# A change to a kernel

A Trainium2 kernel in raw Bass. Each change is traced through the code before it is run; then its result is given, and at the end why.

## The inputs

From the reference program:

~~~python
D_MODEL = 2048
BATCH = 1
SEQ = 256
DEPTH = 2
PLE_DIM = 256
RET_WIDTH = D_MODEL // 2
RET_HEADS = 4
RET_HEAD_DIM = RET_WIDTH // RET_HEADS
RET_CHUNK = 128
RET_ROT_BASE = 10000.0
ATT_HEAD_DIM = 64
ATT_WIDTH = D_MODEL - RET_WIDTH
ATT_HEADS = ATT_WIDTH // ATT_HEAD_DIM
ATT_KV_HEADS = ATT_HEADS // 8
KV_WIDTH = ATT_KV_HEADS * ATT_HEAD_DIM
WINDOW = 128
ROPE_THETA = 10000.0
MIX_WIDTH = RET_WIDTH + ATT_WIDTH
SPLIT_SIZES = [RET_WIDTH, RET_WIDTH, RET_WIDTH, RET_WIDTH, ATT_WIDTH, KV_WIDTH, KV_WIDTH]
IN_WIDTH = sum(SPLIT_SIZES)
SPLIT_POINTS = np.cumsum(SPLIT_SIZES)[:-1].tolist()
D_FF = 5632
CONV_WIDTH = 3
LN_EPS = 1e-5
GN_EPS = 1e-6
DEEPNORM_ALPHA = (2 * DEPTH) ** 0.25
DEEPNORM_BETA = (8 * DEPTH) ** -0.25
kernel_name = "hybrid_retention_swa_sink_deepnorm"
F32 = jnp.float32
~~~

The reference program's inputs, by name, type and shape:

~~~text
x: float32 [1, 256, 2048]
p: float32 [2, 1, 256, 256]
positions: int32 [1, 256]
w_in: float32 [2, 2048, 5376]
w_out: float32 [2, 2048, 2048]
ret_norm_g: float32 [2, 1024]
ret_norm_b: float32 [2, 1024]
attn_sinks: float32 [2, 16]
ln1_g: float32 [2, 2048]
ln1_b: float32 [2, 2048]
w_ffn_up: float32 [2, 2048, 11264]
ffn_conv_w: float32 [2, 3, 11264]
ffn_conv_b: float32 [2, 11264]
w_ffn_down: float32 [2, 5632, 2048]
ln2_g: float32 [2, 2048]
ln2_b: float32 [2, 2048]
w_ple_gate: float32 [2, 2048, 2048]
b_ple_gate: float32 [2, 2048]
w_ple_proj: float32 [2, 256, 2048]
~~~

## The kernel

This version passes the check below. Parts that the changes do not touch are left out, as marked.

~~~python
from contextlib import ExitStack, contextmanager
import numpy as np
import concourse.bass as bass
from concourse import mybir
F32 = mybir.dt.float32
F32R = mybir.dt.float32r
I32 = mybir.dt.int32
ALU = mybir.AluOpType
ACT = mybir.ActivationFunctionType
AX_X = mybir.AxisListType.X
P = 128
D_MODEL, SEQ, DEPTH, PLE_DIM = 2048, 256, 2, 256
D_FF = 5632
M = SEQ // P
KD = D_MODEL // P
RET_HEADS, RET_DIM = 4, 256
RET_WIDTH = RET_HEADS * RET_DIM
ATT_HEADS, ATT_KV, ATT_DIM = 16, 2, 64
ATT_WIDTH = ATT_HEADS * ATT_DIM
RQ, RK, RV, RG, AQ = (n * RET_WIDTH for n in range(5))
AK = AQ + ATT_WIDTH
AV = AK + ATT_KV * ATT_DIM
IN_WIDTH = AV + ATT_KV * ATT_DIM
FREQS = RET_DIM // 2 + ATT_DIM // 2
ALPHA = float((2 * DEPTH) ** 0.25)
LN_EPS, GN_EPS = 1e-5, 1e-6
MASKED = -3.0e38
PANEL = 2048
RAW_SLOTS, SPLIT_SLOTS = 4, 2
BANK = 512
FF_GROUP = 4
FF_GROUPS = D_FF // P // FF_GROUP
KFF = D_FF // P
KV_PANELS = 2
IN_LOOPS, IN_BODY = AK // 1024, 8
OUT_PANELS = KD
PLE_PANELS = PLE_DIM // P
UP_BODY = 8
GATE_PANELS = KD
KV_AT = 0
# ... lines 41 to 56 stand in the diff
    def __init__(self, eng, sem):
        self.eng, self.sem, self.base, self.n = eng, sem, 0, 0
    def __call__(self, instruction):
# ... lines 60 to 63 left out
    def loop(self, count, links):
        base, first = self.base, self.n
        with self.eng.Fori(0, count) as i:
            self.base = base + i * links
# ... lines 68 to 73 stand in the diff
def angle_parts(value, lowest_bits):
    parts = []
    for bit in lowest_bits:
# ... lines 77 to 84 left out
def build(nc, a, out):
    with ExitStack() as ctx:
        def sb(name, shape, dt=F32):
            return ctx.enter_context(nc.sbuf_tensor(name, shape, dt))
        def sem(name):
            return ctx.enter_context(nc.semaphore(name))
        xt = sb("xt", [P, M, D_MODEL])
        work = sb("work", [P, KFF * SEQ])
        xT_hi = sb("xT_hi", [P, KD, SEQ], F32R)
        xT_lo = sb("xT_lo", [P, KD, SEQ], F32R)
        pT_hi = sb("pT_hi", [P, PLE_PANELS, SEQ], F32R)
        pT_lo = sb("pT_lo", [P, PLE_PANELS, SEQ], F32R)
        raw = sb("raw", [P, RAW_SLOTS, PANEL])
        w_hi = sb("w_hi", [P, SPLIT_SLOTS, PANEL], F32R)
        w_lo = sb("w_lo", [P, SPLIT_SLOTS, PANEL], F32R)
        vec = sb("vec", [P, 2, D_MODEL])
# ... lines 101 to 111 left out
        proj = work[:, 0:M * IN_WIDTH].rearrange("p (m c) -> p m c", m=M)
# ... lines 113 to 117 left out
        p_tok = scratch[:, 0:M * PLE_DIM].rearrange("p (m c) -> p m c", m=M)
# ... lines 119 to 130 left out
        ple = scratch[:, 0:4096].rearrange("p (m c) -> p m c", m=M)
        tmp = [scratch[:, 4096:5120], scratch[:, 5120:6144]]
        conv_rows = scratch[:, 4096:4608].rearrange("p (k c) -> p k c", k=4)
        conv = scratch[:, 6144:6144 + 4 * 2 * KFF].rearrange("p (k c) -> p k c", k=4)
        stats = small[:, 0:48].rearrange("p (m s) -> p m s", m=M)
        moments = small[:, 48:52].rearrange("p (m s) -> p m s", m=M)
        rstd = small[:, 52:54]
# ... lines 138 to 144 left out
        conv_group = small[:, 0:32].rearrange("p (k h c) -> p k h c", k=4, h=2)
        ps = ctx.enter_context(nc.psum_tensor("ps", [P, 8, BANK], F32))
# ... lines 147 to 149 left out
        panels_used = sem("panels_used")
# ... lines 151 to 156 left out
        ln_vec_loaded = sem("ln_vec_loaded")
        ple_vec_loaded = sem("ple_vec_loaded")
# ... lines 159 to 162 left out
        x_normed = sem("x_normed")
        transposed = sem("transposed")
        xT_hi_done = sem("xT_hi_done")
        xT_lo_done = sem("xT_lo_done")
        proj_copied = sem("proj_copied")
# ... lines 168 to 191 left out
        sums_taken = sem("sums_taken")
        ln_var = sem("ln_var")
        ln_std = sem("ln_std")
        ple_copied = sem("ple_copied")
        conv_transposed = sem("conv_transposed")
        conv_copied = sem("conv_copied")
        conv_begun = sem("conv_begun")
        conv_group_set = sem("conv_group_set")
# ... lines 200 to 206 stand in the diff
        g_hi = sem("g_hi")
        g_split = sem("g_split")
        waits_met = sem("waits_met")
        act_step = sem("act_step")
        dve_step = sem("dve_step")
        def stand_alone(eng):
            eng.sem_inc(waits_met, 1)
        block = ctx.enter_context(nc.Block())
        @block.sync
        def _(sp):
            def load(l, at, i, step, src, shape):
                s = at % RAW_SLOTS
                k, w = shape
                sp.wait_ge(panels_split, layered(l, PANELS, at + 1) + i * step)
                sp.dma_start(raw[:, s, :].rearrange("p (k w) -> p k w", k=k),
                             src.rearrange("(k p) w -> p k w", p=P)).then_inc(raw_arrived[s], 16)
            sp.dma_start(xt[:, :, :], a["x"][0].rearrange("(m p) c -> p m c", p=P)).then_inc(x_loaded, 16)
            with sp.Fori(0, DEPTH) as l:
                for n in range(KV_PANELS):
                    load(l, KV_AT + n, 0, 0, a["w_in"][l, n * 1024:(n + 1) * 1024, AK:IN_WIDTH], (8, 256))
                with sp.Fori(0, IN_LOOPS) as i:
                    for j in range(IN_BODY):
                        load(l, IN_AT + j, i, IN_BODY,
                             a["w_in"][l, (j % 4) * 512:(j % 4 + 1) * 512, bass.ds(i * 1024 + (j // 4) * 512, 512)],
                             (4, 512))
                for n in range(OUT_PANELS):
# ... lines 233 to 249 stand in the diff
        def _(pool):
            for dst, src in ((ident, "c_ident"), (band, "c_band"), (causal, "c_causal")):
                pool.dma_start(dst[:, :], a[src]).then_inc(consts_loaded, 16)
# ... lines 253 to 255 left out
                               a["positions"][0, m * P:(m + 1) * P].rearrange("(p o) -> p o", o=1)).then_inc(freq_loaded, 16)
            pool.dma_start(freq, a["c_freq"].to_broadcast([P, FREQS])).then_inc(freq_loaded, 16)
            def everywhere(dst, row, signal):
# ... lines 259 to 265 stand in the diff
                everywhere(vec[:, 0, 0:RET_WIDTH], a["ret_norm_g"][bass.ds(l, 1), :], ret_vec_loaded)
                everywhere(vec[:, 0, RET_WIDTH:], a["ret_norm_b"][bass.ds(l, 1), :], ret_vec_loaded)
                everywhere(vec[:, 1, :], a["ln1_g"][bass.ds(l, 1), :], ln_vec_loaded)
# ... lines 269 to 283 stand in the diff
        @block.scalar
        def _(act):
            link = Chain(act, act_step)
            def split(l, at, i=0, step=0):
                act.wait_ge(raw_arrived[at % RAW_SLOTS],
                            (layered(l, PANELS // RAW_SLOTS, at // RAW_SLOTS + 1) + i * (step // RAW_SLOTS)) * 16)
                act.wait_ge(panels_used, layered(l, PANELS, at + 1) + i * step)
                nc.scalar.copy(w_hi[:, at % SPLIT_SLOTS, :], raw[:, at % RAW_SLOTS, :]).then_inc(hi_split, 1)
            def used(l, n):
                return layered(l, PANELS, n + SPLIT_SLOTS)
            def take_transposed(l, first):
                for b in range(XT_BANKS):
                    act.wait_ge(transposed, layered(l, T_BANKS, first + b + 1))
                    nc.scalar.copy(xT_hi[:, 2 * b:2 * b + 2, :].rearrange("p k t -> p (k t)"),
                                   ps[:, b, :]).then_inc(xT_hi_done, 1)
            def norm_root(l, first):
                for m in range(M):
                    act.wait_ge(ln_var, layered(l, 2 * M, first + m + 1))
                    nc.scalar.activation(rstd[:, m:m + 1], rstd[:, m:m + 1], ACT.Sqrt).then_inc(ln_std, 1)
            act.sem_inc(proj_copied, 1)
            act.wait_ge(angles_reduced, 2)
            nc.scalar.activation(sine[:, :, :], angle, ACT.Sin)
            nc.scalar.activation(cosine[:, :, :], fine_k, ACT.Sin).then_inc(tables_made, 1)
# ... lines 307 to 319 stand in the diff
                            split(l, IN_AT + j + 1, i, IN_BODY)
# ... lines 321 to 327 stand in the diff
                    act.wait_ge(qk_transposed, layered(l, QK_BANKS, n + 1))
                    nc.scalar.copy(dst[n].rearrange("p c t -> p (c t)"), ps[:, n % 8, :]).then_inc(qk_copied, 1)
                def exponentials(n):
                    u, keys = n % 2, P * (1 + n // 4)
                    act.wait_ge(max_done, layered(l, UNITS, n + 1))
# ... lines 333 to 336 left out
                def take_probsT(n):
                    u, kc = n % 2, 1 + n // 4
                    act.wait_ge(probsT_done, layered(l, UNITS, n + 1))
                    for b in range(2):
                        nc.scalar.copy(
                            probsT[u][:, 2 * b:2 * b + 2, 0:kc * P],
                            ps[:, 4 + b, :].rearrange("p (h k) -> p h k", h=2)[:, :, 0:kc * P]).then_inc(probsT_copied, 1)
                def take_attention(n):
                    m, quad = n // 4, n % 4
                    act.wait_ge(att_done, layered(l, UNITS, n + 1))
# ... lines 347 to 355 left out
                for h in range(RET_HEADS):
                    act.wait_ge(ret_scores_done, layered(l, RET_HEADS, h + 1))
                    nc.scalar.copy(scoresT[h % 2][:, 256:384], ps[:, h % 2, 256:384]).then_inc(ret_cross_copied, 1)
                    act.wait_ge(ret_done, layered(l, RET_HEADS, h + 1))
                    nc.scalar.copy(ret_y[:, :, h * 256:(h + 1) * 256],
                                   ps[:, 2 + h % 2, :].rearrange("p (m c) -> p m c", m=M)).then_inc(ret_copied, 1)
                nc.scalar.activation(ret_sig, proj[:, :, RG:AQ], ACT.Sigmoid).then_inc(ret_sigmoid, 1)
                act.wait_ge(ret_var, layered(l, 1, 1))
                nc.scalar.activation(ret_rstd, ret_rstd, ACT.Sqrt).then_inc(ret_std, 1)
                for b in range(4):
                    act.wait_ge(ret_transposed, layered(l, 4, b + 1))
                    nc.scalar.copy(xT_hi[:, 2 * b:2 * b + 2, :].rearrange("p k t -> p (k t)"),
# ... lines 368 to 415 stand in the diff
            link = Chain(dve, dve_step)
            tt, ts, stt = nc.vector.tensor_tensor, nc.vector.tensor_scalar, nc.vector.scalar_tensor_tensor
            def used(l, n):
                return layered(l, PANELS, n + SPLIT_SLOTS)
            def split(l, at, i=0, step=0):
                dve.wait_ge(hi_split, layered(l, PANELS, at + 1) + i * step)
                tt(w_lo[:, at % SPLIT_SLOTS, :], raw[:, at % RAW_SLOTS, :],
                   w_hi[:, at % SPLIT_SLOTS, :].bitcast(F32), ALU.subtract).then_inc(panels_split, 1)
            def take_transposed(l, first):
                for b in range(XT_BANKS):
                    dve.wait_ge(xT_hi_done, layered(l, T_BANKS, first + b + 1))
# ... lines 427 to 452 stand in the diff
                cos = cosine[:, m, table:table + half].unsqueeze(1).to_broadcast([P, n, half])
                sin = sine[:, m, table:table + half].unsqueeze(1).to_broadcast([P, n, half])
                x1_sin = rot_a[:, 0:n * half].rearrange("p (h f) -> p h f", h=n)
# ... lines 456 to 459 left out
                link(tt(x2, x2, cos, ALU.mult))
                tt(x1, x1, x2_sin, ALU.subtract)
                link(tt(x2, x2, x1_sin, ALU.add))
# ... lines 463 to 469 stand in the diff
                last = ts(angle[:, m, :], freq, position_f[:, m:m + 1], None, ALU.mult)
            link(last)
            def turns(dst, src, turn):
# ... lines 473 to 485 left out
            link(ts(angle, angle, pi, -pi, ALU.min, ALU.max))
            link(stt(fine_k, angle, -1.0, angle, ALU.mult, ALU.max))
            ts(fine_k, fine_k, -1.0, float(np.pi / 2), ALU.mult, ALU.add).then_inc(angles_reduced, 2)
# ... lines 489 to 495 stand in the diff
                    split(l, KV_AT + n + 1)
                stand_alone(dve)
                with dve.Fori(0, IN_LOOPS) as i:
# ... lines 499 to 502 left out
                dve.wait_ge(proj_copied, layered(l, COPIES, COPIES + 1))
# ... lines 504 to 540 left out
                def take_attention(n):
                    m, quad = n // 4, n % 4
                    dve.wait_ge(att_hi, layered(l, UNITS, n + 1))
                    part = (slice(None), slice(8 + 2 * quad, 10 + 2 * quad), slice(m * P, (m + 1) * P))
# ... lines 545 to 566 left out
                ts(ret_rstd, ret_moments[:, :, :, 1], GN_EPS, None, ALU.add).then_inc(ret_var, 1)
# ... lines 568 to 579 left out
                tt(ret_y, ret_y, ret_sig, ALU.mult).then_inc(ret_gated, 1)
                for b in range(4):
                    dve.wait_ge(ret_hi, layered(l, 4, b + 1))
                    tt(xT_lo[:, 2 * b:2 * b + 2, :].rearrange("p k t -> p (k t)"), ps[:, 4 + b, :],
                       xT_hi[:, 2 * b:2 * b + 2, :].rearrange("p k t -> p (k t)").bitcast(F32),
# ... lines 585 to 699 stand in the diff
                        for j in range(4):
# ... lines 701 to 707 stand in the diff
                           [[k_twice[:, m, kv, :, :].rearrange("p e d -> p (e d)") for m in range(M)]
                            for kv in range(ATT_KV)],
                           [[proj[:, m, c * P:(c + 1) * P] for m in range(M)] for c in range(16)]]
# ... lines 711 to 721 left out
                def scores(n):
                    m, quad, u, keys = n // 4, n % 4, n % 2, P * (1 + n // 4)
                    if n >= 2:
                        pe.wait_ge(max_done, layered(l, UNITS, n - 1))
                    for c in range(2):
                        for e in range(2):
                            half = slice(64 * e, 64 * e + 64)
# ... lines 729 to 772 left out
                for h in range(RET_HEADS):
                    pe.wait_ge(ret_scores_masked, layered(l, RET_HEADS, h + 1))
                    if h >= 2:
                        pe.wait_ge(ret_copied, layered(l, RET_HEADS, h - 1))
                    s, cols = scoresT[h % 2], slice(RV + h * RET_DIM, RV + (h + 1) * RET_DIM)
# ... lines 778 to 780 left out
                    mm(y[:, 1, :], s[:, P:2 * P], proj[:, 1, cols], start=False, stop=True).then_inc(ret_done, 1)
# ... lines 782 to 784 left out
                for b in range(4):
                    for c in (0, 1):
                        for m in range(M):
                            last = transpose(ps[:, 4 + b, c * SEQ + m * P:c * SEQ + (m + 1) * P],
                                             ret_y[:, m, (2 * b + c) * P:(2 * b + c + 1) * P])
# ... lines 790 to 816 stand in the diff
                            products = []
                            for k in range(4):
                                for c in range(FF_GROUP):
                                    w = slice(k * 512 + c * P, k * 512 + (c + 1) * P)
# ... lines 821 to 845 stand in the diff
    att = np.power(f(10000.0), -np.arange(0, ATT_DIM, 2, dtype=f) / f(ATT_DIM))
    i = np.arange(P)
# ... lines 848 to 872 left out
~~~

## The check

Each version is built for the chip and then run in the instruction-level simulator with its race detector on. The run must end, and the outputs must be finite and agree with the reference within bounds. A version can fail by a data race, a semaphore race, a deadlock, NaN or inf, wrong values, a read of memory that it has not written, or a refusal by the build. The simulator fills memory that was never written with NaN and refuses most reads of bytes that still belong to an earlier tile. The race detector takes semaphore waits and drains, with what follows from them, as order. Queue order serves between TensorE's matmuls and transposes, except in the row-tile case below; on another engine it does not order a compute instruction's write after an earlier compute instruction's read, whatever the distance. It also counts as data races, when nothing orders them, two engines on one PSUM bank and 32-partition quadrant, reads included; two matmuls from different row tiles of one tiling mode into one bank and quadrant; and two Pool instructions in which different Q7 cores both read or both write the same 16 partitions, the cores being counted from each operand's start partition. A wait on an engine's compute instruction covers its earlier compute instructions. Most reads of SBUF or PSUM bytes last written under another tensor's name are refused, padding included.

## Change 1, to the kernel above

~~~diff
--- before.py
+++ after.py
@@ -41,16 +41,17 @@
 IN_AT = KV_AT + KV_PANELS
 OUT_AT = IN_AT + IN_LOOPS * IN_BODY
 PLE_AT = OUT_AT + OUT_PANELS
-UP_AT = PLE_AT + PLE_PANELS
-GATE_AT = UP_AT + FF_GROUPS * UP_BODY
-DOWN_AT = GATE_AT + GATE_PANELS
+GATE_AT = PLE_AT + PLE_PANELS
+UP_AT = GATE_AT + GATE_PANELS
+DOWN_AT = UP_AT + FF_GROUPS * UP_BODY
 PANELS = DOWN_AT + KFF
 COPIES = 2 * (1 + 2 * IN_LOOPS)
 XT_BANKS = KD // 2
 T_BANKS = 2 * XT_BANKS + 1
 QK_BANKS = 4 + 1 + 4 + 4
 UNITS = M * ATT_KV * 2
-EVACS = 3 * 8 + 0
+TAPS = 2 * FF_GROUPS
+NORMS = 4
 def layered(l, per_layer, n):
     return l * per_layer + n
 class Chain:
@@ -68,6 +69,7 @@
             yield i
             assert self.n - first == links, (self.n - first, links)
         self.base, self.n = base, first + count * links
+PLE_BANKS = (1, 2, 3, 4, 5, 6, 7, 0)
 SCALE = 160
 TWO_PI = 6283185307179586476925286766559005768394338798750 * 2 ** SCALE // 10 ** 48
 PERIODS = 4096
@@ -200,7 +202,6 @@
         gate_conv = sem("gate_conv")
         gate_sigmoid = sem("gate_sigmoid")
         up_taken = sem("up_taken")
-        gated_done = sem("gated_done")
         ple_sums = sem("ple_sums")
         ple_sigmoid = sem("ple_sigmoid")
         ple_used = sem("ple_used")
@@ -233,17 +234,17 @@
                     load(l, OUT_AT + n, 0, 0, a["w_out"][l, n * P:(n + 1) * P, :], (1, D_MODEL))
                 for n in range(PLE_PANELS):
                     load(l, PLE_AT + n, 0, 0, a["w_ple_proj"][l, n * P:(n + 1) * P, :], (1, D_MODEL))
+                for n in range(GATE_PANELS):
+                    load(l, GATE_AT + n, 0, 0, a["w_ple_gate"][l, n * P:(n + 1) * P, :], (1, D_MODEL))
                 with sp.Fori(0, FF_GROUPS) as i:
                     for j in range(UP_BODY):
                         load(l, UP_AT + j, i, UP_BODY,
                              a["w_ffn_up"][l, (j % 4) * 512:(j % 4 + 1) * 512,
                                            bass.ds(i * 512 + (j // 4) * D_FF, 512)], (4, 512))
-                for n in range(GATE_PANELS):
-                    load(l, GATE_AT + n, 0, 0, a["w_ple_gate"][l, n * P:(n + 1) * P, :], (1, D_MODEL))
                 with sp.Fori(0, KFF // 4) as i:
                     for j in range(4):
                         load(l, DOWN_AT + j, i, 4, a["w_ffn_down"][l, bass.ds(i * 512 + j * P, P), :], (1, D_MODEL))
-            sp.wait_ge(x_normed, 2 * M * DEPTH + M)
+            sp.wait_ge(x_normed, 2 * NORMS * DEPTH + NORMS)
             sp.dma_start(out[0].rearrange("(m p) c -> p m c", p=P), xt[:, :, :]).then_inc(stored, 16)
             sp.wait_ge(stored, 16)
         @block.gpsimd
@@ -259,7 +260,7 @@
                 pool.dma_start(dst, row.to_broadcast([P, row.shape[1]])).then_inc(signal, 16)
             pool.wait_ge(tables_made, 1)
             with pool.Fori(0, DEPTH) as l:
-                pool.wait_ge(x_normed, layered(l, 2 * M, M))
+                pool.wait_ge(x_normed, layered(l, 2 * NORMS, NORMS))
                 stand_alone(pool)
                 pool.dma_start(p_tok, a["p"][l, 0].rearrange("(m p) c -> p m c", p=P)).then_inc(p_loaded, 16)
                 everywhere(sinks[:, :], a["attn_sinks"][bass.ds(l, 1), :], sinks_loaded)
@@ -269,15 +270,15 @@
                 pool.wait_ge(ret_gated, layered(l, 1, 1))
                 stand_alone(pool)
                 everywhere(vec[:, 0, :], a["ln1_b"][bass.ds(l, 1), :], ln_vec_loaded)
-                pool.wait_ge(x_normed, layered(l, 2 * M, 2 * M))
-                stand_alone(pool)
-                everywhere(vec[:, 0, :], a["b_ple_gate"][bass.ds(l, 1), :], ple_vec_loaded)
-                everywhere(vec[:, 1, :], a["ln2_g"][bass.ds(l, 1), :], ln_vec_loaded)
                 for k in range(3):
                     pool.dma_start(conv_rows[0:2 * KFF, k, :],
                                    a["ffn_conv_w"][l, k].rearrange("(c f) -> c f", f=P)).then_inc(conv_loaded, 16)
                 pool.dma_start(conv_rows[0:2 * KFF, 3, :],
                                a["ffn_conv_b"][l].rearrange("(c f) -> c f", f=P)).then_inc(conv_loaded, 16)
+                pool.wait_ge(x_normed, layered(l, 2 * NORMS, 2 * NORMS))
+                stand_alone(pool)
+                everywhere(vec[:, 0, :], a["b_ple_gate"][bass.ds(l, 1), :], ple_vec_loaded)
+                everywhere(vec[:, 1, :], a["ln2_g"][bass.ds(l, 1), :], ln_vec_loaded)
                 pool.wait_ge(ple_sums, layered(l, 4, 4))
                 stand_alone(pool)
                 everywhere(vec[:, 0, :], a["ln2_b"][bass.ds(l, 1), :], ln_vec_loaded)
@@ -307,13 +308,13 @@
             with link.loop(DEPTH, 0) as l:
                 take_transposed(l, 0)
                 act.wait_ge(transposed, layered(l, T_BANKS, XT_BANKS + 1))
-                nc.scalar.copy(pT_hi[:, :, :].rearrange("p k t -> p (k t)"), ps[:, 0, :]).then_inc(xT_hi_done, 1)
+                nc.scalar.copy(pT_hi[:, :, :].rearrange("p k t -> p (k t)"), ps[:, 2, :]).then_inc(xT_hi_done, 1)
                 split(l, 0)
                 for n in range(KV_PANELS):
                     split(l, KV_AT + n + 1)
                 act.wait_ge(panels_used, used(l, IN_AT))
                 for m in range(M):
-                    nc.scalar.copy(proj[:, m, AK:IN_WIDTH], ps[:, 4 + m, 0:256]).then_inc(proj_copied, 1)
+                    nc.scalar.copy(proj[:, m, AK:IN_WIDTH], ps[:, m, 0:256]).then_inc(proj_copied, 1)
                 with act.Fori(0, IN_LOOPS) as i:
                     for half in range(2):
                         for j in range(4 * half, 4 * half + 4):
@@ -321,7 +322,7 @@
                         act.wait_ge(panels_used, used(l, IN_AT + 4 * half + 4) + i * IN_BODY)
                         for m in range(M):
                             nc.scalar.copy(proj[:, m, bass.ds(i * 1024 + half * 512, 512)],
-                                           ps[:, 2 * half + m, :]).then_inc(proj_copied, 1)
+                                           ps[:, 2 - 2 * half + m, :]).then_inc(proj_copied, 1)
                 dst = [aqT[:, 2 * n:2 * n + 2] for n in range(4)] + [akT] \
                     + [rqT[:, 2 * n:2 * n + 2] for n in range(4)] + [rkT[:, 2 * n:2 * n + 2] for n in range(4)]
                 for n in range(QK_BANKS):
@@ -368,48 +369,61 @@
                                    ps[:, 4 + b, :]).then_inc(ret_hi, 1)
                 for n in range(OUT_PANELS):
                     split(l, OUT_AT + n + 1)
+                act.wait_ge(conv_transposed, layered(l, 1, 1))
+                nc.scalar.copy(conv, ps[:, 0, 0:4 * 2 * KFF].rearrange("p (k c) -> p k c", k=4)).then_inc(conv_copied, 1)
+                split(l, PLE_AT + 1)
                 norm_root(l, 0)
-                for n in range(PLE_PANELS):
-                    split(l, PLE_AT + n + 1)
-                act.wait_ge(panels_used, used(l, UP_AT))
-                for b in range(8):
+                split(l, PLE_AT + 2)
+                act.wait_ge(panels_used, used(l, GATE_AT))
+                for b in PLE_BANKS:
                     nc.scalar.copy(ple[:, b // 4, (b % 4) * BANK:(b % 4 + 1) * BANK], ps[:, b, :]).then_inc(ple_copied, 1)
                 take_transposed(l, XT_BANKS + 1)
-                act.wait_ge(conv_transposed, layered(l, 1, 1))
-                nc.scalar.copy(conv, ps[:, 4, 0:4 * 2 * KFF].rearrange("p (k c) -> p k c", k=4)).then_inc(conv_copied, 1)
-                stand_alone(act)
-                with act.Fori(0, FF_GROUPS) as i:
-                    for half in range(2):
-                        for j in range(4 * half, 4 * half + 4):
-                            split(l, UP_AT + j + 1, i, UP_BODY)
+                for n in range(GATE_PANELS):
+                    split(l, GATE_AT + n + 1)
+                def begin_conv(half, p, i):
+                    if p < 2:
                         act.wait_ge(panels_used, used(l, UP_AT + 4 * half + 4) + i * UP_BODY)
-                        if half == 0:
-                            act.wait_ge(conv_group_set, layered(l, FF_GROUPS, 1) + i)
-                        for c in range(FF_GROUP):
+                        act.wait_ge(conv_group_set, layered(l, TAPS, half + 1) + i * 2)
+                        for c in (2 * p, 2 * p + 1):
                             if half == 0:
                                 dst = work[:, bass.ds(i * (FF_GROUP * SEQ) + c * SEQ, SEQ)]
                             else:
                                 dst = tmp[1][:, c * SEQ:(c + 1) * SEQ]
                             last = nc.scalar.activation(
-                                dst, ps[:, 2 * half + c // 2, (c % 2) * SEQ:(c % 2 + 1) * SEQ], ACT.Identity,
+                                dst, ps[:, 2 * half + p, (c % 2) * SEQ:(c % 2 + 1) * SEQ], ACT.Identity,
                                 bias=conv_group[:, 3, half, c:c + 1], scale=conv_group[:, 2, half, c:c + 1])
-                            if c % 2:
-                                last.then_inc(conv_begun, 1)
-                        if half == 0:
-                            act.wait_ge(gate_conv, layered(l, FF_GROUPS, 2) + i)
-                            stand_alone(act)
-                            nc.scalar.activation(tmp[0], work[:, bass.ds(i * (FF_GROUP * SEQ), FF_GROUP * SEQ)],
-                                                 ACT.Sigmoid).then_inc(gate_sigmoid, 1)
-                for n in range(GATE_PANELS - 1):
-                    split(l, GATE_AT + n + 1)
+                        last.then_inc(conv_begun, 1)
+                    elif p == 2 and half == 0:
+                        act.wait_ge(gate_conv, layered(l, FF_GROUPS, 2) + i)
+                        stand_alone(act)
+                        nc.scalar.activation(tmp[0], work[:, bass.ds(i * (FF_GROUP * SEQ), FF_GROUP * SEQ)],
+                                             ACT.Sigmoid).then_inc(gate_sigmoid, 1)
                 for n in range(4):
+                    split(l, UP_AT + n + 1)
                     act.wait_ge(ple_sums, layered(l, 4, n + 1))
                     nc.scalar.activation(tmp[n % 2], tmp[n % 2], ACT.Sigmoid).then_inc(ple_sigmoid, 1)
-                with act.Fori(0, KFF // 4) as i:
+                with act.Fori(0, FF_GROUPS - 1) as i:
+                    for j in range(UP_BODY):
+                        split(l, UP_AT + 4 + j + 1, i, UP_BODY)
+                        begin_conv(j // 4, j % 4, i)
+                def down_step(j, i):
+                    split(l, DOWN_AT + j, i, 4)
+                    act.wait_ge(panels_used, used(l, DOWN_AT + j - 3) + i * 4)
+                    nc.scalar.copy(xT_hi[:, j % 4, :], work[:, bass.ds(i * (4 * SEQ) + j * SEQ, SEQ)]).then_inc(g_hi, 1)
+                for j in range(4):
+                    if j < 3:
+                        split(l, DOWN_AT - 4 + j + 1)
+                    else:
+                        down_step(0, 0)
+                    begin_conv(0, j, FF_GROUPS - 1)
+                for j in range(4):
+                    down_step(j + 1, 0)
+                    begin_conv(1, j, FF_GROUPS - 1)
+                with act.Fori(1, KFF // 4 - 1) as i:
                     for j in range(4):
-                        split(l, DOWN_AT + j, i, 4)
-                        act.wait_ge(panels_used, used(l, DOWN_AT + j - 3) + i * 4)
-                        nc.scalar.copy(xT_hi[:, j, :], work[:, bass.ds(i * (4 * SEQ) + j * SEQ, SEQ)]).then_inc(g_hi, 1)
+                        down_step(j + 1, i)
+                for j in range(3):
+                    down_step(j + 1, KFF // 4 - 1)
                 norm_root(l, M)
         @block.vector
         def _(dve):
@@ -427,26 +441,29 @@
                     tt(xT_lo[:, 2 * b:2 * b + 2, :].rearrange("p k t -> p (k t)"), ps[:, b, :],
                        xT_hi[:, 2 * b:2 * b + 2, :].rearrange("p k t -> p (k t)").bitcast(F32),
                        ALU.subtract).then_inc(xT_lo_done, 1)
-            def add_and_norm(l, products, factor, first):
+            def add_and_norm(l, products, factor, norm, between=lambda: None):
                 dve.wait_ge(panels_used, used(l, products))
+                for b in range(8):
+                    part = xt[:, b // 4, (b % 4) * BANK:(b % 4 + 1) * BANK]
+                    stt(part, part, factor, ps[:, b, :], ALU.mult, ALU.add).then_inc(sums_taken, 1)
+                between()
                 for m in range(M):
-                    for n in range(4):
-                        part = xt[:, m, n * BANK:(n + 1) * BANK]
-                        stt(part, part, factor, ps[:, 4 * m + n, :], ALU.mult, ALU.add).then_inc(sums_taken, 1)
-                    dve.wait_ge(sums_taken, layered(l, 16, 8 * first // M + 4 * m + 4))
+                    dve.wait_ge(sums_taken, layered(l, 16, 8 * norm + 4 * m + 4))
                     for n in range(4):
                         last = nc.vector.bn_stats(stats[:, m, 6 * n:6 * n + 6], xt[:, m, n * BANK:(n + 1) * BANK])
                     link(last)
                     stand_alone(dve)
                     link(nc.vector.bn_aggr(moments[:, m, :], stats[:, m, :]))
                     ts(rstd[:, m:m + 1], moments[:, m, 1:2], LN_EPS, None, ALU.add).then_inc(ln_var, 1)
-                dve.wait_ge(ln_vec_loaded, layered(l, 64, 32 * (1 + first // M)))
                 for m in range(M):
-                    dve.wait_ge(ln_std, layered(l, 2 * M, first + m + 1))
+                    dve.wait_ge(ln_std, layered(l, 2 * M, norm * M + m + 1))
                     link(nc.vector.reciprocal(rstd[:, m:m + 1], rstd[:, m:m + 1]))
-                    link(stt(xt[:, m, :], xt[:, m, :], moments[:, m, 0:1], vec[:, 1, :], ALU.subtract, ALU.mult))
-                    stt(xt[:, m, :], xt[:, m, :], rstd[:, m:m + 1], vec[:, 0, :],
-                        ALU.mult, ALU.add).then_inc(x_normed, 1)
+                dve.wait_ge(ln_vec_loaded, layered(l, 64, 32 * (1 + norm)))
+                for part in range(NORMS):
+                    m, cols = part % M, slice(part // M * 1024, part // M * 1024 + 1024)
+                    x = xt[:, m, cols]
+                    link(stt(x, x, moments[:, m, 0:1], vec[:, 1, cols], ALU.subtract, ALU.mult))
+                    stt(x, x, rstd[:, m:m + 1], vec[:, 0, cols], ALU.mult, ALU.add).then_inc(x_normed, 1)
             def rotate(heads, table, m):
                 n, half = heads.shape[1], heads.shape[3]
                 x1, x2 = heads[:, :, 0, :], heads[:, :, 1, :]
@@ -463,7 +480,7 @@
             dve.sem_inc(panels_split, RAW_SLOTS)
             dve.sem_inc(gate_conv, 1)
             dve.sem_inc(up_taken, 1)
-            dve.sem_inc(x_normed, M)
+            dve.sem_inc(x_normed, NORMS)
             dve.wait_ge(freq_loaded, 16 * (M + 1))
             link(nc.vector.tensor_copy(position_f[:, :], position[:, :]))
             for m in range(M):
@@ -489,7 +506,7 @@
             with link.loop(DEPTH, LINKS) as l:
                 take_transposed(l, 0)
                 dve.wait_ge(xT_hi_done, layered(l, T_BANKS, XT_BANKS + 1))
-                tt(pT_lo[:, :, :].rearrange("p k t -> p (k t)"), ps[:, 0, :],
+                tt(pT_lo[:, :, :].rearrange("p k t -> p (k t)"), ps[:, 2, :],
                    pT_hi[:, :, :].rearrange("p k t -> p (k t)").bitcast(F32), ALU.subtract).then_inc(xT_lo_done, 1)
                 split(l, 0)
                 for n in range(KV_PANELS):
@@ -585,115 +602,139 @@
                        ALU.subtract).then_inc(ret_lo, 1)
                 for n in range(OUT_PANELS):
                     split(l, OUT_AT + n + 1)
-                add_and_norm(l, PLE_AT, ALPHA, 0)
-                for n in range(PLE_PANELS):
-                    split(l, PLE_AT + n + 1)
+                add_and_norm(l, PLE_AT, ALPHA, 0, lambda: split(l, PLE_AT + 1))
+                split(l, PLE_AT + 2)
                 take_transposed(l, XT_BANKS + 1)
+                for n in range(GATE_PANELS):
+                    split(l, GATE_AT + n + 1)
+                def set_taps(half, i):
+                    link(nc.vector.tensor_copy(conv_group[:, :, half, :],
+                                               conv[:, :, bass.ds(i * FF_GROUP + half * KFF, FF_GROUP)]))
+                    dve.sem_inc(conv_group_set, 1)
+                def convolve(half, p, i, next_taps=True):
+                    group = work[:, bass.ds(i * (FF_GROUP * SEQ), FF_GROUP * SEQ)]
+                    if p < 2:
+                        dve.wait_ge(conv_begun, layered(l, 4 * FF_GROUPS, 2 * half + p + 1) + i * 4)
+                        for back in (1, 2):
+                            for c in (2 * p, 2 * p + 1):
+                                u = ps[:, 2 * half + p, (c % 2) * SEQ:(c % 2 + 1) * SEQ - back]
+                                if half == 0:
+                                    dst = work[:, bass.ds(i * (FF_GROUP * SEQ) + c * SEQ + back, SEQ - back)]
+                                else:
+                                    dst = tmp[1][:, c * SEQ + back:(c + 1) * SEQ]
+                                last = stt(dst, u, conv_group[:, 2 - back, half, c:c + 1], dst, ALU.mult, ALU.add)
+                            link(last)
+                        if p == 1:
+                            dve.sem_inc((gate_conv, up_taken)[half], 1)
+                    elif p == 2:
+                        if half == 0:
+                            dve.wait_ge(gate_sigmoid, layered(l, FF_GROUPS, 1) + i)
+                        link(tt(group, group, tmp[half], ALU.mult))
+                    elif next_taps:
+                        set_taps(1 - half, i + half)
                 dve.wait_ge(conv_copied, layered(l, 1, 1))
-                stand_alone(dve)
-                with link.loop(FF_GROUPS, UP_LINKS) as i:
-                    for half in range(2):
-                        link(nc.vector.tensor_copy(conv_group[:, :, half, :],
-                                                   conv[:, :, bass.ds(i * FF_GROUP + half * KFF, FF_GROUP)]))
-                    dve.sem_inc(conv_group_set, 1)
-                    for half in range(2):
-                        for j in range(4 * half, 4 * half + 4):
-                            split(l, UP_AT + j + 1, i, UP_BODY)
-                        for b in range(2):
-                            dve.wait_ge(conv_begun, layered(l, 4 * FF_GROUPS, 2 * half + b + 1) + i * 4)
-                            for back in (1, 2):
-                                for c in (2 * b, 2 * b + 1):
-                                    u = ps[:, 2 * half + b, (c % 2) * SEQ:(c % 2 + 1) * SEQ - back]
-                                    if half == 0:
-                                        dst = work[:, bass.ds(i * (FF_GROUP * SEQ) + c * SEQ + back, SEQ - back)]
-                                    else:
-                                        dst = tmp[1][:, c * SEQ + back:(c + 1) * SEQ]
-                                    last = stt(dst, u, conv_group[:, 2 - back, half, c:c + 1], dst, ALU.mult, ALU.add)
-                                link(last)
-                        group = work[:, bass.ds(i * (FF_GROUP * SEQ), FF_GROUP * SEQ)]
-                        if half == 0:
-                            dve.sem_inc(gate_conv, 1)
-                            dve.wait_ge(gate_sigmoid, layered(l, FF_GROUPS, 1) + i)
-                            link(tt(group, group, tmp[0], ALU.mult))
-                        else:
-                            dve.sem_inc(up_taken, 1)
-                            link(tt(group, group, tmp[1], ALU.mult))
-                dve.sem_inc(gated_done, 1)
-                for n in range(GATE_PANELS - 1):
-                    split(l, GATE_AT + n + 1)
+                set_taps(0, 0)
                 dve.wait_ge(ple_vec_loaded, layered(l, 16, 16))
-                dve.wait_ge(panels_used, used(l, DOWN_AT))
+                def finish_ple(n):
+                    m, cols = n // 2, slice((n % 2) * 1024, (n % 2 + 1) * 1024)
+                    dve.wait_ge(ple_sigmoid, layered(l, 4, n + 1))
+                    link(tt(ple[:, m, cols], ple[:, m, cols], tmp[n % 2], ALU.mult))
+                    link(stt(xt[:, m, cols], xt[:, m, cols], ALPHA, ple[:, m, cols], ALU.mult, ALU.add))
                 for n in range(4):
+                    split(l, UP_AT + n + 1)
                     m, cols = n // 2, slice((n % 2) * 1024, (n % 2 + 1) * 1024)
+                    if n == 0:
+                        dve.wait_ge(panels_used, used(l, UP_AT))
+                    if n >= 2:
+                        finish_ple(n - 2)
                     tt(tmp[n % 2].rearrange("p (b c) -> p b c", b=2), ps[:, 2 * n:2 * n + 2, :],
                        vec[:, 0, cols].rearrange("p (b c) -> p b c", b=2), ALU.add).then_inc(ple_sums, 1)
-                    if n % 2:
-                        for k in (n - 1, n):
-                            c = slice((k % 2) * 1024, (k % 2 + 1) * 1024)
-                            dve.wait_ge(ple_sigmoid, layered(l, 4, k + 1))
-                            link(tt(ple[:, m, c], ple[:, m, c], tmp[k % 2], ALU.mult))
-                            link(stt(xt[:, m, c], xt[:, m, c], ALPHA, ple[:, m, c], ALU.mult, ALU.add))
+                finish_ple(2)
+                finish_ple(3)
                 stand_alone(dve)
-                with dve.Fori(0, KFF // 4) as i:
+                with link.loop(FF_GROUPS - 1, UP_LINKS) as i:
+                    for j in range(UP_BODY):
+                        split(l, UP_AT + 4 + j + 1, i, UP_BODY)
+                        convolve(j // 4, j % 4, i)
+                def down_step(j, i):
+                    split(l, DOWN_AT + j, i, 4)
+                    dve.wait_ge(g_hi, layered(l, KFF, j + 1) + i * 4)
+                    tt(xT_lo[:, j % 4, :], work[:, bass.ds(i * (4 * SEQ) + j * SEQ, SEQ)],
+                       xT_hi[:, j % 4, :].bitcast(F32), ALU.subtract).then_inc(g_split, 1)
+                for j in range(4):
+                    if j < 3:
+                        split(l, DOWN_AT - 4 + j + 1)
+                    else:
+                        down_step(0, 0)
+                    convolve(0, j, FF_GROUPS - 1)
+                for j in range(4):
+                    down_step(j + 1, 0)
+                    convolve(1, j, FF_GROUPS - 1, next_taps=False)
+                stand_alone(dve)
+                with dve.Fori(1, KFF // 4 - 1) as i:
                     for j in range(4):
-                        split(l, DOWN_AT + j, i, 4)
-                        dve.wait_ge(g_hi, layered(l, KFF, j + 1) + i * 4)
-                        tt(xT_lo[:, j, :], work[:, bass.ds(i * (4 * SEQ) + j * SEQ, SEQ)],
-                           xT_hi[:, j, :].bitcast(F32), ALU.subtract).then_inc(g_split, 1)
-                add_and_norm(l, PANELS, 1.0, M)
+                        down_step(j + 1, i)
+                for j in range(3):
+                    down_step(j + 1, KFF // 4 - 1)
+                add_and_norm(l, PANELS, 1.0, 1)
         @block.tensor
         def _(pe):
             mm = nc.tensor.matmul
             def panel(l, at, i, step, products):
                 pe.wait_ge(panels_split, layered(l, PANELS, at + 1 + RAW_SLOTS) + i * step)
-                for bank, hi, lo, x_hi, x_lo, first, last, flip in products:
+                for bank, hi, lo, x_hi, x_lo, first, last, flip, wait in products:
+                    if wait:
+                        pe.wait_ge(*wait)
                     pairs = ((x_hi, lo), (x_hi, hi), (x_lo, hi))
                     for n, (x, w) in enumerate(pairs):
                         lhs, rhs = (w, x) if flip else (x, w)
                         done = mm(bank, lhs, rhs, start=first and n == 0, stop=last and n == 2,
                                   skip_group_check=flip)
                 done.then_inc(panels_used, 1)
-            def tokens_by_columns(s, k_chunks, width, x_slots, banks, first, last, xh=xT_hi, xl=xT_lo):
+            def tokens_by_columns(s, k_chunks, width, x_slots, banks, first, last, xh=xT_hi, xl=xT_lo,
+                                  order=None, waits={}):
+                order = order or [(m, n) for m in range(M) for n in range((width + BANK - 1) // BANK)]
                 found = []
                 for k in range(k_chunks):
-                    for m in range(M):
-                        for n in range((width + BANK - 1) // BANK):
-                            lo, hi = k * width + n * BANK, k * width + min(width, (n + 1) * BANK)
-                            x = (slice(None), x_slots[k], slice(m * P, (m + 1) * P))
-                            found.append((banks(m, n)[:, 0:hi - lo], w_hi[:, s, lo:hi], w_lo[:, s, lo:hi], xh[x], xl[x],
-                                          first and k == 0, last and k == k_chunks - 1, False))
+                    for m, n in order:
+                        lo, hi = k * width + n * BANK, k * width + min(width, (n + 1) * BANK)
+                        x = (slice(None), x_slots[k], slice(m * P, (m + 1) * P))
+                        found.append((banks(m, n)[:, 0:hi - lo], w_hi[:, s, lo:hi], w_lo[:, s, lo:hi], xh[x], xl[x],
+                                      first and k == 0, last and k == k_chunks - 1, False, waits.get((m, n))))
                 return found
             def transpose(dst, src):
                 return nc.tensor.transpose(dst, src, ident[:, :])
-            def transpose_x(l, first):
+            def transpose_x(l, norm):
                 for b in range(XT_BANKS):
+                    if b % 4 == 0:
+                        pe.wait_ge(x_normed, layered(l, 2 * NORMS, NORMS * norm + (b // 4 + 1) * M))
+                    if norm == 1:
+                        pe.wait_ge(ple_copied, layered(l, 8, PLE_BANKS.index(b) + 1))
                     for k in (2 * b, 2 * b + 1):
                         for m in range(M):
                             col = (k % 2) * SEQ + m * P
                             last = transpose(ps[:, b, col:col + P], xt[:, m, k * P:(k + 1) * P])
                     last.then_inc(transposed, 1)
-            def wide(l, at, n, k, banks8=lambda m, n: ps[:, 4 * m + n, :], last=False, i=0, step=0, first=False,
-                     slot=None, xh=xT_hi, xl=xT_lo):
-                panel(l, at + n, i, step,
-                      tokens_by_columns((at + n) % SPLIT_SLOTS, 1, D_MODEL, [k if slot is None else slot], banks8,
-                                        first, last, xh, xl))
+            def wide(l, at, slot, first, last, i=0, step=0, xh=xT_hi, xl=xT_lo, order=None, waits={}):
+                panel(l, at, i, step,
+                      tokens_by_columns(at % SPLIT_SLOTS, 1, D_MODEL, [slot], lambda m, n: ps[:, 4 * m + n, :],
+                                        first, last, xh, xl, order, waits))
             pe.sem_inc(panels_used, SPLIT_SLOTS)
             pe.wait_ge(x_loaded, 16)
             pe.wait_ge(consts_loaded, 64)
             with pe.Fori(0, DEPTH) as l:
-                pe.wait_ge(x_normed, layered(l, 2 * M, M))
                 transpose_x(l, 0)
                 pe.wait_ge(p_loaded, layered(l, 16, 16))
-                pe.wait_ge(xT_lo_done, layered(l, T_BANKS, 1))
+                pe.wait_ge(xT_lo_done, layered(l, T_BANKS, 3))
                 for k in range(PLE_PANELS):
                     for m in range(M):
-                        last = transpose(ps[:, 0, k * SEQ + m * P:k * SEQ + (m + 1) * P], p_tok[:, m, k * P:(k + 1) * P])
+                        last = transpose(ps[:, 2, k * SEQ + m * P:k * SEQ + (m + 1) * P], p_tok[:, m, k * P:(k + 1) * P])
                 last.then_inc(transposed, 1)
-                pe.wait_ge(xT_lo_done, layered(l, T_BANKS, XT_BANKS + 1))
                 for n in range(KV_PANELS):
+                    pe.wait_ge(xT_lo_done, layered(l, T_BANKS, 4 if n == 0 else XT_BANKS + 1))
                     panel(l, KV_AT + n, 0, 0,
                           tokens_by_columns((KV_AT + n) % SPLIT_SLOTS, 8, 256, range(8 * n, 8 * n + 8),
-                                            lambda m, n: ps[:, 4 + m, :], n == 0, n == 1))
+                                            lambda m, n: ps[:, m, :], n == 0, n == 1))
                 with pe.Fori(0, IN_LOOPS) as i:
                     for half in range(2):
                         pe.wait_ge(proj_copied, layered(l, COPIES, 2 * half + 1) + i * 4)
@@ -701,7 +742,7 @@
                             at = IN_AT + 4 * half + j
                             panel(l, at, i, IN_BODY,
                                   tokens_by_columns(at % SPLIT_SLOTS, 4, 512, range(4 * j, 4 * j + 4),
-                                                    lambda m, n: ps[:, 2 * half + m, :], j == 0, j == 3))
+                                                    lambda m, n: ps[:, 2 - 2 * half + m, :], j == 0, j == 3))
                 pe.wait_ge(rotated, layered(l, 1, 1))
                 pe.wait_ge(proj_copied, layered(l, COPIES, COPIES + 1))
                 sources = [[[proj[:, m, AQ + c * P:AQ + (c + 1) * P] for m in range(M)] for c in range(8)],
@@ -790,27 +831,27 @@
                     last.then_inc(ret_transposed, 1)
                 pe.wait_ge(ret_lo, layered(l, 4, 4))
                 for n in range(OUT_PANELS):
-                    wide(l, OUT_AT, n, n, first=n == 0, last=n == OUT_PANELS - 1)
-                pe.wait_ge(sums_taken, layered(l, 16, 8))
-                for n in range(PLE_PANELS):
-                    wide(l, PLE_AT, n, n, first=n == 0, last=n == PLE_PANELS - 1, xh=pT_hi, xl=pT_lo)
-                pe.wait_ge(x_normed, layered(l, 2 * M, 2 * M))
-                pe.wait_ge(ple_copied, layered(l, 8, 8))
-                transpose_x(l, XT_BANKS + 1)
+                    wide(l, OUT_AT + n, n, n == 0, n == OUT_PANELS - 1)
                 pe.wait_ge(conv_loaded, layered(l, 64, 64))
-                pe.wait_ge(xT_lo_done, layered(l, T_BANKS, T_BANKS - 3))
+                pe.wait_ge(sums_taken, layered(l, 16, 1))
                 for k in range(4):
-                    last = nc.tensor.transpose(ps[:, 4, k * 2 * KFF:(k + 1) * 2 * KFF], conv_rows[0:2 * KFF, k, :],
+                    last = nc.tensor.transpose(ps[:, 0, k * 2 * KFF:(k + 1) * 2 * KFF], conv_rows[0:2 * KFF, k, :],
                                                ident[0:2 * KFF, 0:2 * KFF])
                 last.then_inc(conv_transposed, 1)
+                order = [(b // 4, b % 4) for b in PLE_BANKS]
+                waits = {(b // 4, b % 4): (sums_taken, layered(l, 16, b + 1)) for b in PLE_BANKS if b}
+                waits[0, 0] = (conv_copied, layered(l, 1, 1))
+                for n in range(PLE_PANELS):
+                    wide(l, PLE_AT + n, n, n == 0, n == PLE_PANELS - 1, xh=pT_hi, xl=pT_lo, order=order,
+                         waits=waits if n == 0 else {})
+                transpose_x(l, 1)
                 pe.wait_ge(xT_lo_done, layered(l, T_BANKS, T_BANKS))
-                stand_alone(pe)
+                for n in range(GATE_PANELS):
+                    wide(l, GATE_AT + n, n, n == 0, n == GATE_PANELS - 1)
                 with pe.Fori(0, FF_GROUPS) as i:
                     for half in range(2):
-                        if half == 0:
-                            pe.wait_ge(gate_conv, layered(l, FF_GROUPS, 1) + i)
-                        else:
-                            pe.wait_ge(up_taken, layered(l, FF_GROUPS, 1) + i)
+                        pe.wait_ge(ple_sums, layered(l, 4, half + 1))
+                        pe.wait_ge((gate_conv, up_taken)[half], layered(l, FF_GROUPS, 1) + i)
                         for j in range(4):
                             at = UP_AT + 4 * half + j
                             s = at % SPLIT_SLOTS
@@ -821,25 +862,25 @@
                                     products.append((ps[:, 2 * half + c // 2, (c % 2) * SEQ:(c % 2 + 1) * SEQ],
                                                      w_hi[:, s, w], w_lo[:, s, w],
                                                      xT_hi[:, 4 * j + k, :], xT_lo[:, 4 * j + k, :],
-                                                     j == 0 and k == 0 and c % 2 == 0, j == 3 and k == 3, True))
+                                                     j == 0 and k == 0 and c % 2 == 0, j == 3 and k == 3, True, None))
                             panel(l, at, i, UP_BODY, products)
-                pe.wait_ge(gate_conv, layered(l, FF_GROUPS, FF_GROUPS + 1))
-                pe.wait_ge(up_taken, layered(l, FF_GROUPS, FF_GROUPS + 1))
-                for n in range(GATE_PANELS):
-                    wide(l, GATE_AT, n, n, first=n == 0, last=n == GATE_PANELS - 1)
                 pe.wait_ge(ple_sums, layered(l, 4, 4))
-                def down(j, i, first, last):
-                    pe.wait_ge(g_split, layered(l, KFF, j % 4 + 1) + i * 4)
-                    wide(l, DOWN_AT, j % 4, j % 4, i=i, step=4, first=first, last=last)
-                for j in range(4):
-                    down(j, 0, j == 0, False)
+                order = [(1, n) for n in range(4)] + [(0, n) for n in range(4)]
+                waits = {(0, 0): (gate_conv, layered(l, FF_GROUPS, FF_GROUPS + 1)),
+                         (0, 2): (up_taken, layered(l, FF_GROUPS, FF_GROUPS + 1))}
+                def down(j, i, first=False, last=False, waits={}):
+                    pe.wait_ge(g_split, layered(l, KFF, j + 1) + i * 4)
+                    wide(l, DOWN_AT + j, j, first, last, i=i, step=4, order=order, waits=waits)
+                down(0, 0, first=True, waits=waits)
+                for j in range(1, 4):
+                    down(j, 0)
                 with pe.Fori(1, KFF // 4 - 1) as i:
                     for j in range(4):
-                        down(j, i, False, False)
+                        down(j, i)
                 for j in range(4):
-                    down(j, KFF // 4 - 1, False, j == 3)
-UP_LINKS = 2 + 2 * 4 + 2
-LINKS = (3 + 1) * 2 + (3 + 1) * 2 + UNITS * 3 + UNITS * 2 + 2 * RET_HEADS * M + 5 + 2 * (2 * M + 2 * M) + FF_GROUPS * UP_LINKS + 8
+                    down(j, KFF // 4 - 1, last=j == 3)
+UP_LINKS = 2 * (2 * 2 + 1 + 1)
+LINKS = 2 * M * 4 + UNITS * 5 + 2 * RET_HEADS * M + 5 + 2 * (3 * M + NORMS) + 1 + 8 + FF_GROUPS * UP_LINKS - 1
 def constants():
     f = np.float32
     ret = f(1.0) / np.power(f(10000.0), np.linspace(0.0, 1.0, RET_DIM // 2, dtype=f))
~~~

### Trace

1. Hunks in order.
 - Constants: GATE panels move before UP. TAPS=22 and NORMS=4 replace EVACS.
 - PLE_BANKS is added; `gated_done` goes.
 - sync: GATE loads move before UP; the last `x_normed` wait changes.
 - Pool: `x_normed` counts change, and the conv_rows DMAs move up behind `ret_gated`.
 - ACT: p transposes use bank 2, KV banks 0/1, IN banks 2/3 then 0/1. The conv copy comes from bank 0, PLE copies follow PLE_BANKS, and UP and DOWN are software-pipelined with `begin_conv` and `down_step`.
 - DVE: `add_and_norm` takes 8 sums first and normalises in four parts; `set_taps`, `convolve`, `finish_ple` and `down_step` are added.
 - PE: per-product waits, early bank reuse, GATE before UP, DOWN in bank order 4-7, 0-3.
 - UP_LINKS and LINKS change.

2. Panel numbering. Is every panel split once, in order? OUT ends with split(PLE_AT). Then come PLE_AT+1, PLE_AT+2=GATE_AT, GATE_AT+1..UP_AT, and UP_AT+1..+4. The ten-trip loop gives UP_AT+5..+12 at i=0 and ends at UP_AT+84. The tail gives DOWN_AT-3..-1 (UP_AT+85..87), DOWN_AT, then DOWN_AT+1..+4. The loop i=1..9 ends at DOWN_AT+40, and the last three are +41..+43. KFF is 44, so the count closes. The sync loads use the same order.

3. Link counts. The norms have 3M+4=10 links each, 20 for two. `finish_ple` gives 8 and `set_taps(0,0)` 1. Each half of a group gives 2+2+1+1=6, so UP_LINKS=12, and the last group lacks one `set_taps`, hence the -1. LINKS agrees for the visible parts, and the other terms keep their values.

4. `x_normed`. It starts at 4 and gains 8 a layer. PE waits 8l+4·norm+2 for banks 0-3 and +4 for banks 4-7. Parts 0 and 1 are columns 0:1024 of both m, which is what banks 0-3 transpose. Pool's 8l+4 and 8l+8 and sync's 20 agree.

5. Start of a layer. Does the p transpose collide in bank 2? It waits for `xT_lo_done` 17l+3, and DVE increments that after ACT's copy of the same bank, so both readers are past. KV panel 0 reads chunks 0-7 and waits for 4 banks; panel 1 waits for 9. IN half 0 uses banks 2/3, covered by that 9. Half 1 at i=0 waits for `proj_copied` 22l+3: the initial 1 plus two KV copies, which frees banks 0/1. At i=1 the values are 5 and 7, the two halves of i=0. Closed.

6. End of OUT. Bank 0: PE waits `sums_taken` 16l+1, transposes conv_rows, ACT copies, and `waits[0, 0]` is `conv_copied`. Other banks b wait for 16l+b+1. ACT holds split(PLE_AT+1) behind `conv_transposed`; DVE's eight sums precede its own split, so no cycle forms here. The second transpose waits on `ple_copied`, and bank 0 is eighth in PLE_BANKS, so all eight are out.

7. conv_rows at scratch 4096:4608 is now written after `ret_gated`. `ret_y` is still read by PE after that, and its location is in the left-out lines 119-130. This cannot be settled from the printed lines. Later, tmp[0] overwrites conv_rows only after `panels_used` for UP_AT, hence after the PE transposes.

8. PLE gate sums. UP half 0 uses banks 0/1 and waits for `ple_sums` 4l+1; half 1 uses banks 2/3 and waits for 4l+2. DVE read exactly those banks at n=0 and n=1. The split of UP_AT+2 needs panel UP_AT, which needs only `ple_sums` 4l+1, already given by DVE at n=0. No cycle.

9. Steady UP loop, group i. Split UP_AT+8i+8 at j=3 needs panels up to UP_AT+8i+6, in half 1 of group i. PE waits there for `up_taken` 11l+1+i, given in group i-1. Split +12 at j=7 needs panels up to +10 of the next group, whose `gate_conv` came at j=1. `set_taps` rewrites taps only after DVE met the matching `conv_begun`. Closed for i=0, a middle trip and i=9.

10. xT slots at the turn to DOWN. `down_step(0, 0)` writes slot 0 after panel DOWN_AT-4, the last UP panel that reads slots 0-3. Slot 1 waits for DOWN_AT-3. Closed.

11. The last group's second half. ACT and DVE both run `down_step(j + 1, 0)` and then the conv part `(1, j)`. Can PE feed these splits? ACT's split waits with `act.wait_ge(panels_used, layered(l, PANELS, at + 1) + i * step)`. `panels_used` starts at 2 (`pe.sem_inc(panels_used, SPLIT_SLOTS)`), so at=DOWN_AT+1 needs panel DOWN_AT-1, and at=DOWN_AT+2 needs panel DOWN_AT.
 - j=0: split DOWN_AT+1 needs only the last UP panel, which finishes. begin_conv(1,0) and convolve(1,0) then run on banks 2.
 - j=1: `down_step(2, 0)` comes first. ACT waits for panel DOWN_AT.

12. What does panel DOWN_AT need? PE runs `down(0, 0, first=True, waits=waits)`, with `(0, 2): (up_taken, layered(l, FF_GROUPS, FF_GROUPS + 1))`, which is 11l+12. Its `panels_used` increment is on the last matmul, beyond that wait. `up_taken` starts at 1 and gains one per group: after ten groups of this layer it is 11l+11. The twelfth is `dve.sem_inc((gate_conv, up_taken)[half], 1)` at p==1, in convolve(1, 1, 10).

13. Can DVE reach convolve(1, 1, 10)? At j=1 it is still in `down_step(2, 0)`, whose split waits on `hi_split` of panel DOWN_AT+2. That comes from the ACT copy held in step 11. ACT's begin_conv(1, 1, 10), which DVE also needs for `conv_begun`, stands behind the same wait. The cycle: ACT split DOWN_AT+2 → PE panel DOWN_AT → `up_taken` 12 → DVE convolve(1,1) → DVE split DOWN_AT+2 → ACT split DOWN_AT+2.

14. Could another increment break it? The only other printed one is the initial `dve.sem_inc(up_taken, 1)`, already counted. The bank order in `down` puts banks 4-7 first, which postpones the wait within the panel, but the panel cannot complete without banks 2/3. The `gate_conv` wait at (0,0) is met at j=1 of the first half, so it is not part of the cycle. Extra RAW_SLOTS do not help, as the limit is the two split slots.

15. Weighing. The cycle holds on every schedule, in layer 0 already. The only open place met before it is conv_rows after `ret_gated`, which is possible but not shown. Both norms, the bank reuse and the link counts close. The forecast is a hang at the turn from the last UP group to the DOWN panels.

Verdict before the run: it deadlocks (chance of passing: 3 in 100).

### Result

The version deadlocked.

~~~text
DeadlockException: Deadlock detected!
simulate(): machine quiescent with 20 timeline(s) still parked — deadlock:
  Core 0: DVE waits for ACT, ACT waits for PE, PE waits for DVE.
  The program has branches, so an instruction said to be still to come may never run.
  Core 0: DVE is stuck at I-2912 (TensorTensor, kernel.py:436): hi_split (Sem104) i
~~~

## Trying a fix

Steps 11 to 13 found this fault. The message's DVE, parked at line 436 on `hi_split`, is the split of panel DOWN_AT+2 in `down_step(2, 0)`. A repair must put `begin_conv(1, 1)` and `convolve(1, 1)` before that split on both engines; either swap alone leaves the ring.

~~~diff
--- before.py
+++ after.py
@@ -418,6 +418,6 @@
                     begin_conv(0, j, FF_GROUPS - 1)
                 for j in range(4):
+                    begin_conv(1, j, FF_GROUPS - 1)
                     down_step(j + 1, 0)
-                    begin_conv(1, j, FF_GROUPS - 1)
                 with act.Fori(1, KFF // 4 - 1) as i:
                     for j in range(4):
@@ -669,6 +669,6 @@
                     convolve(0, j, FF_GROUPS - 1)
                 for j in range(4):
+                    convolve(1, j, FF_GROUPS - 1, next_taps=False)
                     down_step(j + 1, 0)
-                    convolve(1, j, FF_GROUPS - 1, next_taps=False)
                 stand_alone(dve)
                 with dve.Fori(1, KFF // 4 - 1) as i:
~~~

`convolve(1, 1)` now raises `up_taken` to 11l+12 before either engine asks for panel DOWN_AT. `begin_conv(1, 0)` needs only panel DOWN_AT-1, split in the first half, and taps set by `convolve(0, 3)`. Panels, links and `g_hi` keep their counts. The remaining risk is what the hang hid: races in the DOWN panels or the second layer. A pass is likely. Chance of passing: 84 in 100.

The patched version passed the check.

The pass bears out the repair; the patched version was not run on a chip. It cures the cycle, but the swap also puts `split` of DOWN_AT+1 behind part 0 and DOWN_AT+3 behind part 2; by the printed code, moving only part 1 to j=0 on both engines would also break the cycle, though that was not run.

"before either engine asks" is false for ACT: it may wait first, having issued `begin_conv(1, 1)`. That the parked split is DOWN_AT+2 is inferred; the message names no panel. "A repair must" holds only while `SPLIT_SLOTS` is 2 and panel DOWN_AT writes banks 2 and 3.

## Why change 1 failed

Rule, from the code: `panels_used` starts at 2, so the split of panel `at` needs panel at-2 finished. All that PE waits for up to the end of that panel must be signalled by work that does not stand behind the split, directly or through another engine.

Before the change, all `up_taken` increments of a layer preceded the DOWN splits.

A chip would hang too (not run): the Trainium skill's page on debugging hangs lists unsatisfiable semaphore waits as a cause.

The trace in hindsight. The forecast before the run was right, and steps 11 to 13 decided it.

Step 8 says panel UP_AT "needs only `ple_sums` 4l+1". PE also waits for `gate_conv` at 11l+1 and, in `panel`, for `panels_split`. The initial increment, with the eleven of each earlier layer, meets the former, and DVE's split of UP_AT, the last of its GATE loop, meets the latter, so its conclusion stands.

Step 7 rested on left-out lines about where `ret_y` lies. The patched version keeps the same early conv_rows DMAs and passed, so the simulator raised no objection there.

To carry over. When a split two panels ahead is interleaved with the tail of the previous phase, check that each signal PE needs by the end of the earlier panel, and all that this signal waits for on other engines, stands before that split on its own engine; moving the waits later inside the panel does not help if the panel must finish.
